# A change to a kernel

A Trainium2 kernel in raw Bass. Each change is traced through the code before it is run; then its result is given, and at the end why.

## The inputs

From the reference program:

~~~python
D_MODEL = 1024
BATCH = 1
SEQ = 512
DEPTH = 1
GRID_W = 64
NA_HEADS = 8
NA_HEAD_DIM = 64
NA_WIDTH = NA_HEADS * NA_HEAD_DIM
NA_KH_MAX = 8
NA_KW = 16
HY_WIDTH = 512
HY_ORDER = 2
HY_SHORT_K = 3
HY_EMB_DIM = 33
HY_FILTER_HIDDEN = 64
HY_FAST_DECAY_PCT = 0.3
HY_SLOW_DECAY_PCT = 1.5
HY_DECAY_TARGET = 1e-2
N_DIR = 2
N_BRANCH = 2
D_FF = 2816
QKV_COLS = 3 * NA_WIDTH
HY_COLS = (HY_ORDER + 1) * HY_WIDTH
GATE_COLS = N_BRANCH * D_MODEL
IN_COLS = QKV_COLS + HY_COLS + GATE_COLS
DN_ALPHA = (2 * DEPTH) ** 0.25
DN_BETA = (8 * DEPTH) ** -0.25
LN_EPS = 1e-5
kernel_name = 'hybrid_na2d_hyena_macaron_deepnorm'
~~~

The reference program's inputs, by name, type and shape:

~~~text
x: float32 [1, 512, 1024]
ln1_g: float32 [1, 1024]
ln1_b: float32 [1, 1024]
ffn1_w1: float32 [1, 1024, 2816]
ffn1_w3: float32 [1, 1024, 2816]
ffn1_w2: float32 [1, 2816, 1024]
w_in: float32 [1, 1024, 5120]
b_gate: float32 [1, 2048]
na_rpb: float32 [1, 8, 15, 31]
hy_short_w: float32 [1, 3, 1536]
hy_short_b: float32 [1, 1536]
hy_filt_w1: float32 [1, 33, 64]
hy_filt_b1: float32 [1, 64]
hy_filt_w2: float32 [1, 64, 64]
hy_filt_b2: float32 [1, 64]
hy_filt_w3: float32 [1, 64, 2048]
hy_filt_b3: float32 [1, 2048]
hy_filt_freq: float32 [1, 64]
hy_bias: float32 [1, 2, 512]
w_pa: float32 [1, 512, 1024]
w_pb: float32 [1, 512, 1024]
w_out: float32 [1, 1024, 1024]
ln2_g: float32 [1, 1024]
ln2_b: float32 [1, 1024]
ffn2_w1: float32 [1, 1024, 2816]
ffn2_w3: float32 [1, 1024, 2816]
ffn2_w2: float32 [1, 2816, 1024]
ln3_g: float32 [1, 1024]
ln3_b: float32 [1, 1024]
~~~

## The kernel

This version passes the check below. Parts that the changes do not touch are left out, as marked.

~~~python
from contextlib import ExitStack
import numpy as np
import concourse.bass as bass
from concourse import mybir
F32 = mybir.dt.float32
F32R = mybir.dt.float32r
ALU = mybir.AluOpType
ACT = mybir.ActivationFunctionType
AX = mybir.AxisListType
P = 128
D_MODEL, SEQ, D_FF = 1024, 512, 2816
GRID_W, KW, KH = 64, 16, 8
ROWS = SEQ // GRID_W
HEADS, HEAD_DIM = 8, 64
HY_WIDTH, HY_ORDER, EMB, HID = 512, 2, 33, 64
DEPTH = 1
ALPHA = (2 * DEPTH) ** 0.25
LN_EPS = 1e-5
DT = D_MODEL // P
FT = D_FF // P
CT = HY_WIDTH // P
TT = SEQ // P
HALF = SEQ // 2
UP_W = DT * P
DOWN_K = FT // 2
DOWN_W = DOWN_K * P
SLOTS = 4
UP_UNITS, DOWN_UNITS = 2 * FT, 2 * DT
FFN_UNITS = UP_UNITS + DOWN_UNITS
FFN_SLOTS = UP_UNITS + 2 * DOWN_UNITS
U_HYENA, U_Q, U_K, U_V, U_MIX, U_OUT = 0, 3 * CT, 4 * CT, 5 * CT, 6 * CT, 6 * CT + 3 * DT
MIX_UNITS = U_OUT + DT
RESIDUAL_TILES = DT
C_LN = 0
C_GATE = C_LN + 6 * DT
C_SW = C_GATE + 2 * DT
C_SB = C_SW + 9 * CT
C_HB = C_SB + 3 * CT
N_PARAM = C_HB + HY_ORDER * CT
SEG = (KH - 1) * (2 * KW - 1) + 2 * KW
BLOCKS = GRID_W // KW
KEYS = 2 * P
MASKED = -1e30
MAGIC = 1.5 * 2 ** 23
TWO_PI_PARTS = (6.28125, 0.0019350051879882812, 3.019916050561733e-07)
class Steps:
    def __init__(self, eng, sem):
        self.eng, self.sem, self.n, self.turn, self.first = eng, sem, 0, None, 0
    def then(self, ins):
        ins.then_inc(self.sem, 1)
        self.n += 1
        self.eng.wait_ge(self.sem, self.n if self.turn is None else self.turn + self.n)
    def loop(self, i, per_turn):
        self.turn, self.first, self.per_turn = i * per_turn, self.n, per_turn
    def end(self, turns):
        assert self.n - self.first == self.per_turn, (self.n - self.first, self.per_turn)
        self.n = self.first + turns * self.per_turn
        self.turn = None
def build(nc, xT, params, up1, down1, mix_units, up2, down2, ident, dft, feat, filt1, filt2, filt_cols,
          filt3, decay, rpb_seg, na_mask, out):
    with ExitStack() as ctx:
        base = (nc.sbuf_base + 63) // 64 * 64
        KB = 1024
        def at(name, shape, dt, offset):
            return nc.alloc_sbuf_tensor_at(name, shape, dt, offset=base + offset)
        def sem(name):
            return ctx.enter_context(nc.semaphore(name))
        x_hi = at("x_hi", [P, DT, SEQ], F32R, 0)
        x_lo = at("x_lo", [P, DT, SEQ], F32R, 16 * KB)
        ring_hi = at("ring_hi", [P, SLOTS * UP_W], F32R, 32 * KB)
        ring_lo = at("ring_lo", [P, SLOTS * UP_W], F32R, 48 * KB)
        raw = at("raw", [P, 2, DOWN_W], F32, 64 * KB)
        fixed = 64 * KB + 2 * DOWN_W * 4
        par = at("par", [P, N_PARAM], F32, fixed)
        mean_of = at("mean_of", [P, P], F32, fixed + 512)
# ... lines 76 to 82 left out
        R = fixed + 3712 + 576
# ... lines 84 to 87 left out
        h_lo = at("h_lo", [P, FT, SEQ], F32R, R + 60 * KB)
        squares = at("squares", [P, 2, SEQ], F32, R + 104 * KB)
        rstd = at("rstd", [P, SEQ], F32, R + 108 * KB)
        y_sum = at("y_sum", [P, SEQ], F32, R + 110 * KB)
        shift = at("shift", [P, SEQ], F32, R + 112 * KB)
        square_sum = at("square_sum", [P, SEQ], F32, R + 114 * KB)
        offset_sq = at("offset_sq", [P, SEQ], F32, R + 116 * KB)
        feat_sb = at("feat_sb", [EMB, SEQ], F32, R + 118 * KB)
        hid1 = at("hid1", [HID, SEQ], F32, R + 120 * KB)
        arg = at("arg", [HID, SEQ], F32, R + 122 * KB)
        hid = at("hid", [HID + 1, SEQ], F32, R + 124 * KB)
        turns = at("turns", [HID, SEQ], F32, R + 126 * KB)
        z0 = at("z0", [P, CT, SEQ], F32, R)
# ... lines 101 to 140 left out
        ps = [ctx.enter_context(nc.psum_tensor(f"ps{n}", [P, SEQ], F32)) for n in range(8)]
        MEAN, VAR = ps[6], ps[7]
        raw_loaded = [sem("raw_loaded0"), sem("raw_loaded1")]
        x_loaded = [sem(f"x_loaded{n}") for n in range(4)]
        small_loaded, filt_loaded = sem("small_loaded"), sem("filt_loaded")
        mixer_loaded, na_loaded, stored = sem("mixer_loaded"), sem("na_loaded"), sem("stored")
        unit_hi, unit_lo, ring_freed = sem("unit_hi"), sem("unit_lo"), sem("ring_freed")
        mean_set = sem("mean_set")
        x_hi_ready, x_ready = sem("x_hi_ready"), sem("x_ready")
        up_freed, gate_ready = sem("up_freed"), sem("gate_ready")
        h_hi_ready, h_ready = sem("h_hi_ready"), sem("h_ready")
        res_freed = sem("res_freed")
        y_summed, shift_mm, shifted, c_summed = sem("y_summed"), sem("shift_mm"), sem("shifted"), sem("c_summed")
        squared, square_added, mean_ready, var_ready = (
            sem("squared"), sem("square_added"), sem("mean_ready"), sem("var_ready"))
        offset_ready, var_eps, std_ready = sem("offset_ready"), sem("var_eps"), sem("std_ready")
        scaled, final_ready = sem("scaled"), sem("final_ready")
        dve_step, pool_step, act_step = sem("dve_step"), sem("pool_step"), sem("act_step")
        hid_mm, arg_ready, hid_ready, ones_row = sem("hid_mm"), sem("arg_ready"), sem("hid_ready"), sem("ones_row")
        dft_hi_ready, dft_ready = sem("dft_hi_ready"), sem("dft_ready")
        proj_freed, pad_ready, conv_ready = sem("proj_freed"), sem("pad_ready"), sem("conv_ready")
        w_f3_ready, filt_mm, taps_made, taps_hi_ready, taps_ready = (
# ... lines 163 to 179 left out
        SHIFT_TILES = 4
        SHIFT_AFTER = (6, 5, 6)
        UNIT0 = {"ffn1": 0, "mix": FFN_UNITS, "ffn2": FFN_UNITS + MIX_UNITS}
        SLOT0 = {"ffn1": 0, "mix": FFN_SLOTS, "ffn2": FFN_SLOTS + MIX_UNITS}
        def pad_of(n):
            return u_pad1 if n >= 8 and n % 2 == 0 else u_pad
        AHEAD = 3
        def used(phase, slots):
            return SLOTS + SLOT0[phase] + slots
        block = ctx.enter_context(nc.Block())
        @block.sync
        def _(sp):
            for q in range(4):
                sp.dma_start(y[:, 2 * q:2 * q + 2, :], xT[:, 2 * q:2 * q + 2, :]).then_inc(x_loaded[q], 16)
                if q < 2:
                    sp.dma_start(raw[:, q, 0:UP_W], up1[q]).then_inc(raw_loaded[q], 16)
            sp.dma_start(par[:], params).then_inc(small_loaded, 16)
            sp.dma_start(eye[:], ident).then_inc(small_loaded, 16)
            sp.dma_start(feat_sb[:], feat).then_inc(filt_loaded, 16)
            sp.dma_start(w_f1[:], filt1).then_inc(filt_loaded, 16)
            sp.dma_start(w_f2[:], filt2).then_inc(filt_loaded, 16)
            sp.dma_start(f_cols[:], filt_cols).then_inc(filt_loaded, 16)
            def units(src, width, n, first):
                with sp.Fori(0, n // 2) as i:
                    for s in range(2):
                        sp.wait_ge(unit_lo, i * 2 + (first + s - 1))
                        sp.dma_start(raw[:, s, 0:width], src[i * 2 + s]).then_inc(raw_loaded[s], 16)
            def ffn(up, down, u0):
                skip = 2 if u0 == 0 else 0
                units(up[skip:], UP_W, UP_UNITS - skip, u0 + skip)
                units(down, DOWN_W, DOWN_UNITS, u0 + UP_UNITS)
            ffn(up1, down1, 0)
            u0 = UNIT0["mix"]
            units(mix_units[0:4], UP_W, 4, u0)
            sp.wait_ge(ring_freed, used("ffn1", FFN_SLOTS))
            sp.dma_start(dft_raw[:], dft).then_inc(mixer_loaded, 16)
            sp.dma_start(w_f3[:], filt3).then_inc(mixer_loaded, 16)
            sp.dma_start(decay_sb[:], decay).then_inc(mixer_loaded, 16)
            units(mix_units[4:U_MIX], UP_W, U_MIX - 4, u0 + 4)
            sp.wait_ge(spec_made, 8)
            sp.dma_start(seg_sb[:], rpb_seg).then_inc(na_loaded, 16)
            sp.dma_start(mask_sb[:], na_mask).then_inc(na_loaded, 16)
            units(mix_units[U_MIX:], UP_W, MIX_UNITS - U_MIX, u0 + U_MIX)
            ffn(up2, down2, UNIT0["ffn2"])
            for d in range(DT):
                sp.wait_ge(final_ready, d + 1)
                sp.dma_start(out[:, d, :], y[:, d, :]).then_inc(stored, 16)
            sp.wait_ge(stored, 16 * DT)
        @block.gpsimd
        def _(pool):
            pool.sem_inc(ring_freed, SLOTS)
            def split(slot, width, raw_slot, unit):
                hi = ring_hi[:, slot * UP_W:slot * UP_W + width]
                lo = ring_lo[:, slot * UP_W:slot * UP_W + width]
                pool.wait_ge(unit_hi, unit + 1)
                pool.tensor_tensor(lo, raw[:, raw_slot, 0:width], hi.bitcast(F32), ALU.subtract
                                   ).then_inc(unit_lo, 1)
            def square_adds(n):
                for d in range(1, DT - 1):
                    pool.wait_ge(squared, n * DT + d + 1)
                    other = squares[:, 0, :] if d == 1 else square_sum[:]
                    if d > 1:
                        pool.wait_ge(square_added, n * (DT - 2) + d - 1)
                    pool.tensor_tensor(square_sum[:], other, squares[:, d % 2, :], ALU.add
                                       ).then_inc(square_added, 1)
            def up_units(n, unit0):
                with pool.Fori(0, n // SLOTS) as i:
                    for s in range(SLOTS):
                        split(s, UP_W, s % 2, i * SLOTS + (unit0 + s))
            def down_units(unit0):
                with pool.Fori(0, DOWN_UNITS // 2) as i:
                    for s in range(2):
                        split(2 * s, DOWN_W, s, i * 2 + (unit0 + s))
            up_units(UP_UNITS, 0)
            down_units(UP_UNITS)
            square_adds(0)
            u0 = UNIT0["mix"]
            mix_lo_done = [0]
            def mix_lo(n):
                while mix_lo_done[0] <= n:
                    m = mix_lo_done[0]
                    split(m % SLOTS, UP_W, m % 2, u0 + m)
                    mix_lo_done[0] += 1
            def energy_tile(n):
                t, sq = n % TT, tap_sq[n % 2]
                pool.wait_ge(taps_hi_ready, 2 * n + 2)
                if t == 0 and n:
                    pool.wait_ge(energy_mm, 1)
                for way in range(2):
                    if t == 0 and way == 0:
                        continue
                    first = sq[:, 0, :] if t == 0 else energy[:]
                    if not (n == 0 and way == 1):
                        pool.wait_ge(energy_ready, 2 * n + way - 1 - (n // TT))
                    pool.tensor_tensor(energy[:], first, sq[:, way, :], ALU.add).then_inc(energy_ready, 1)
            def sin_terms(o, kt):
                zs = spec_z[:, kt, 1]
                if kt == 0:
                    pool.wait_ge(spec_freed, 12 + 4 * o)
                if o or kt:
                    pool.wait_ge(spec_made, 2 * (2 * o + kt))
                pool.tensor_tensor(prod[1][:], zs, spec_k[o][:, kt, 1], ALU.mult).then_inc(sin_products, 1)
                pool.tensor_tensor(zs, zs, spec_k[o][:, kt, 0], ALU.mult).then_inc(sin_products, 1)
            mix_lo(3)
            pool.wait_ge(mixer_loaded, 48)
            pool.wait_ge(dft_hi_ready, 1)
            pool.tensor_tensor(dft_lo[:], dft_raw[:], dft_hi[:].bitcast(F32), ALU.subtract).then_inc(dft_ready, 1)
            for n in range(2 * TT):
                mix_lo(AHEAD + (n if n <= TT else (n + TT) // 2))
                energy_tile(n)
# ... lines 290 to 295 left out
            mix_lo(U_MIX + 3)
            pool.wait_ge(na_loaded, 32)
            pool.wait_ge(gated, 2 * CT)
            for h in range(HEADS):
                if h >= 2:
                    pool.wait_ge(scored, 2 * (h - 1))
                pos = 0
                for c0, cols in ((8, 8), (8, 8), (16, 16), (0, 16), (16, 16), (0, 16), (16, 8), (16, 8)):
# ... lines 304 to 307 left out
                        "p (r c) -> p r c", r=ROWS)
                    last = pool.tensor_tensor(there(bias_sb[:, h % 2]), seg, there(mask_sb[:]), ALU.add)
                    pos += w
                last.then_inc(bias_ready, 1)
            up_units(MIX_UNITS - U_MIX - 4, u0 + U_MIX + 4)
            square_adds(1)
            up_units(UP_UNITS, UNIT0["ffn2"])
            down_units(UNIT0["ffn2"] + UP_UNITS)
            square_adds(2)
        @block.tensor
        def _(pe):
            def mm3(out_ps, lhs_hi, lhs_lo, rhs_hi, rhs_lo, start, stop, **kw):
                pe.matmul(out_ps, lhs_hi, rhs_hi, start=start, stop=False, **kw)
                pe.matmul(out_ps, lhs_hi, rhs_lo, start=False, stop=False, **kw)
                return pe.matmul(out_ps, lhs_lo, rhs_hi, start=False, stop=stop, **kw)
            def tile_of(slot, k):
                a = slot * UP_W + k * P
                return ring_hi[:, a:a + P], ring_lo[:, a:a + P]
            def unit_times(slot, out_ps, mov_hi, mov_lo, tiles=DT, first=0, start=True, stop=True):
                for k in range(tiles):
                    w_hi, w_lo = tile_of(slot, k + first)
                    last = mm3(out_ps, w_hi, w_lo, mov_hi(k), mov_lo(k), start and k == 0,
                               stop and k == tiles - 1)
                return last
            x_tile = (lambda k: x_hi[:, k, :], lambda k: x_lo[:, k, :])
            def first_pair(unit0, x_count):
                for s in range(2):
                    pe.wait_ge(unit_lo, unit0 + s + 1)
                for k in range(DT):
                    pe.wait_ge(x_ready, x_count + k + 1)
                    for s in range(2):
                        w_hi, w_lo = tile_of(s, k)
                        last = mm3(ps[s][:], w_hi, w_lo, x_hi[:, k, :], x_lo[:, k, :], k == 0, k == DT - 1)
                        if k == DT - 1:
                            last.then_inc(ring_freed, 1)
            def ffn_up(f, unit0, x_count):
                def turn(i, parts_of_turn):
                    for s in parts_of_turn:
                        if s % 2 == 0:
                            pe.wait_ge(up_freed, i * 2 + (f * FT + s // 2 + 1))
                        pe.wait_ge(unit_lo, i * SLOTS + (unit0 + s + 1))
                        unit_times(s, ps[s][:], *x_tile).then_inc(ring_freed, 1)
                pe.wait_ge(up_freed, f * FT + 1)
                first_pair(unit0, x_count)
                turn(0, (2, 3))
                with pe.Fori(1, FT // 2) as i:
                    turn(i, range(SLOTS))
            def ffn_down(f, r0, unit0):
                def out_tile(p, i=0):
                    pe.wait_ge(res_freed, i * 2 + (r0 + p + 1))
                    for half in range(2):
                        pe.wait_ge(unit_lo, i * 4 + (unit0 + 2 * p + half + 1))
                        for k in range(DOWN_K):
                            j = half * DOWN_K + k
# ... lines 362 to 372 left out
                if f == 0:
                    pe.wait_ge(hid_ready, 1)
                    pe.matmul(ps[7][0:HID, :], w_f2[:], hid1[:], start=True, stop=True).then_inc(hid_mm, 1)
                out_tile(DT - 2)
                out_tile(DT - 1)
            def shift_sum(n):
                pe.wait_ge(y_summed, n + 1)
                pe.matmul(MEAN[:], mean_of[:], y_sum[:], start=True, stop=True).then_inc(shift_mm, 1)
            def layer_norm(n):
                pe.wait_ge(c_summed, n + 1)
                pe.matmul(MEAN[:], mean_of[:], y_sum[:], start=True, stop=False)
                pe.wait_ge(res_freed, 2 + (n + 1) * DT)
                pe.matmul(MEAN[:], mean_of[:], y[:, DT - 1, :], start=False, stop=True).then_inc(mean_ready, 1)
                pe.wait_ge(square_added, (n + 1) * (DT - 2))
                pe.matmul(VAR[:], mean_of[:], square_sum[:], start=True, stop=False)
                pe.wait_ge(squared, (n + 1) * DT)
                pe.matmul(VAR[:], mean_of[:], squares[:, 1, :], start=False, stop=True).then_inc(var_ready, 1)
            pe.wait_ge(mean_set, 3)
            ffn_up(0, 0, 0)
            pe.wait_ge(filt_loaded, 64)
            pe.matmul(ps[7][0:HID, :], w_f1[:], feat_sb[:], start=True, stop=True).then_inc(hid_mm, 1)
            ffn_down(0, 0, UP_UNITS)
            layer_norm(0)
            u0 = UNIT0["mix"]
            def project(n):
                pe.wait_ge(proj_freed, n + 1)
                pe.wait_ge(unit_lo, u0 + n + 1)
                unit_times(n % SLOTS, ps[n % 2][:], *x_tile).then_inc(ring_freed, 1)
            def filter_tile(n):
                o, t = n // TT, n % TT
                if n >= 2:
                    pe.wait_ge(taps_made, n - 1)
                if n == TT:
                    pe.wait_ge(spec_freed, 4)
                tokens = hid[:, t * P:(t + 1) * P]
                for way in range(2):
                    col = (way * HY_ORDER + o) * HY_WIDTH
                    last = pe.matmul(ps[2 + 2 * (n % 2) + way][:], tokens, w_f3[:, col:col + HY_WIDTH],
                                     start=True, stop=True)
                last.then_inc(filt_mm, 1)
            def spectrum(v0, src, kinds):
                for kt in range(2):
                    for rs in range(2):
                        v = v0 + 2 * kt + rs
                        if v - v0 >= 2:
                            pe.wait_ge(spec_freed, v - 1)
                        for odd in range(2):
                            for t in range(2):
                                hi, lo = (w[:, 2 * rs + odd, t, kt * P:(kt + 1) * P] for w in (dft_hi, dft_lo))
                                s_hi, s_lo = src(rs, 2 * odd + t)
                                last = mm3(ps[2 + 2 * rs + odd][:], hi, lo, s_hi, s_lo, t == 0, t == 1)
                        last.then_inc(spec_mm, 1)
            taps = lambda rs, t: (taps_hi[:, rs, t, :], taps_lo[:, rs, t, :])
            z_of = lambda rs, t: (zy_hi[:, t, :], zy_lo[:, t, :])
            def energy_sum(o):
                pe.wait_ge(energy_ready, (2 * TT - 1) * (o + 1))
                for c in range(CT):
                    last = pe.matmul(ps[7][:, o * CT + c:o * CT + c + 1], energy[:, c * P:(c + 1) * P], mean_of[:, 0:1],
                                     start=True, stop=True)
                last.then_inc(energy_mm, 1)
            def turn_z(o):
                for t in range(TT):
                    if t >= 2:
                        pe.wait_ge(z_ready, o * TT + t - 1)
                    if o == 0 and t == 1:
                        pe.wait_ge(energy_eps, 1)
                    for c in range(CT):
                        last = pe.transpose(ps[6 + t % 2][:, c * P:(c + 1) * P],
                                            parts[o][:, c, t * P:(t + 1) * P], eye[:])
                    last.then_inc(zt_ready, 1)
# ... lines 443 to 483 left out
            FILL = (((7, 8, 9), (10,), (11,)), ((12, 13, 14), (15,), (16, 17, 18, 19)))
# ... lines 485 to 524 left out
            def turn_probs(h):
                for j in range(2):
                    pe.wait_ge(prob_ready, 2 * h + j + 1)
                    if h >= 1:
                        pe.wait_ge(pt_ready, 2 * (h - 1) + j + 1)
                    for n in range(4):
                        last = pe.transpose(ps[4 + j][:, n * P:(n + 1) * P],
                                            probs[:, h % 3, 2 * j + n // 2, (n % 2) * P:(n % 2 + 1) * P], eye[:])
                    last.then_inc(pt_mm, 1)
# ... lines 534 to 590 left out
        def _(act):
            def split_x(pairs):
                for q in pairs:
                    act.wait_ge(x_loaded[q], 16)
                    for d in (2 * q, 2 * q + 1):
                        act.activation(x_hi[:, d, :], y[:, d, :], ACT.Copy).then_inc(x_hi_ready, 1)
            def unit_hi_of(width, slot, raw_slot, nth_load, slots_taken):
                act.wait_ge(raw_loaded[raw_slot], nth_load * 16)
                act.wait_ge(ring_freed, slots_taken)
                act.activation(ring_hi[:, slot * UP_W:slot * UP_W + width], raw[:, raw_slot, 0:width],
                               ACT.Copy).then_inc(unit_hi, 1)
            def up_hi(phase, n, i=0):
                unit_hi_of(UP_W, n % SLOTS, n % 2, i * 2 + (UNIT0[phase] // 2 + n // 2 + 1),
                           i * 4 + (SLOT0[phase] + n + 1))
            def down_hi(phase, n, i=0):
                unit_hi_of(DOWN_W, 2 * (n % 2), n % 2, i + ((UNIT0[phase] + UP_UNITS) // 2 + n // 2 + 1),
                           i * 4 + (SLOT0[phase] + UP_UNITS + 2 * (n + 1)))
            mix_hi_done = [0]
            def mix_hi(n):
                while mix_hi_done[0] <= min(n, MIX_UNITS - 1):
                    up_hi("mix", mix_hi_done[0])
                    mix_hi_done[0] += 1
            def ffn_up(f):
                phase = ("ffn1", "ffn2")[f]
                def tile(j, p, i):
                    act.wait_ge(ring_freed, i * 4 + used(phase, 2 * j + 2))
                    act.activation(act_gate[p], ps[2 * p][:], ACT.Silu).then_inc(gate_ready, 1)
                    act.wait_ge(up_freed, i * 2 + (2 + f * FT + j + 1))
                    act.activation(h_hi[:, i * 2 + j, :], h_prod[p], ACT.Copy).then_inc(h_hi_ready, 1)
                with act.Fori(0, FT // 2 - 1) as i:
                    for p in range(2):
                        up_hi(phase, 2 * p + AHEAD, i)
                        up_hi(phase, 2 * p + AHEAD + 1, i)
                        tile(p, p, i)
                up_hi(phase, UP_UNITS - 1)
                tile(FT - 2, 0, 0)
                down_hi(phase, 0)
                tile(FT - 1, 1, 0)
                down_hi(phase, 1)
                if f == 0:
                    act.wait_ge(arg_ready, 1)
                    act.activation(hid1[:], arg[:], ACT.Sin).then_inc(hid_ready, 1)
                with act.Fori(0, DOWN_UNITS // 2 - 1) as i:
                    for s in range(2):
                        down_hi(phase, 2 + s, i)
                if f == 0:
                    act.wait_ge(arg_ready, 2)
                    act.activation(hid[0:HID, :], arg[:], ACT.Sin).then_inc(hid_ready, 1)
            def layer_norm(n, last):
                for d in range(DT):
                    if d < SHIFT_AFTER[n]:
                        act.wait_ge(shifted, sum(SHIFT_AFTER[:n]) + d + 1)
                    else:
                        act.wait_ge(res_freed, 2 + n * DT + d + 1)
                    if d >= 2:
                        act.wait_ge(square_added, n * (DT - 2) + max(d - 2, 1))
                    act.activation(squares[:, d % 2, :], y[:, d, :], ACT.Square).then_inc(squared, 1)
                    if d == DT - 2:
                        act.activation(one[:], mean_of[:, 0:1], ACT.Sqrt)
                        if n == 0:
                            mix_hi(1)
                        if n == 1:
                            up_hi("ffn2", 0)
                            up_hi("ffn2", 1)
                act.wait_ge(mean_ready, n + 1)
                act.activation(offset_sq[:], MEAN[:], ACT.Square).then_inc(offset_ready, 1)
                act.wait_ge(var_eps, n + 1)
                act.activation(rstd[:], rstd[:], ACT.Sqrt).then_inc(std_ready, 1)
                if n == 0:
                    mix_hi(3)
                if n == 1:
                    up_hi("ffn2", 2)
                for d in range(DT):
                    b = par[:, (2 * n + 1) * DT + d:(2 * n + 1) * DT + d + 1]
                    act.wait_ge(scaled, n * DT + d + 1)
                    if last:
                        act.activation(y[:, d, :], y[:, d, :], ACT.Identity, bias=b).then_inc(final_ready, 1)
                    else:
                        act.activation(x_hi[:, d, :], y[:, d, :], ACT.Identity, bias=b).then_inc(x_hi_ready, 1)
            split_x((0,))
            up_hi("ffn1", 0)
            split_x((1,))
            up_hi("ffn1", 1)
            split_x((2, 3))
            up_hi("ffn1", 2)
            ffn_up(0)
            act.wait_ge(small_loaded, 32)
            layer_norm(0, False)
            act.wait_ge(mixer_loaded, 48)
            act.activation(dft_hi[:], dft_raw[:], ACT.Copy).then_inc(dft_hi_ready, 1)
            act.wait_ge(mean_set, 3)
            def pad_part(n):
# ... lines 683 to 688 left out
                act.wait_ge(ring_freed, used("mix", n + 1))
                act.activation(pad_of(n)[:, 1:SEQ + 1], ps[n % 2][:], ACT.Copy).then_inc(pad_ready, 1)
                act.activation(parts[part][:, c, :].rearrange("p (two s) -> p s two", two=2),
                               ps[n % 2][:].rearrange("p (s two) -> p s two", two=2), ACT.Identity,
# ... lines 693 to 696 left out
            def by_group(dst, bank):
                act.activation(dst[:, 0:P].rearrange("p (s r w) -> p s r w", s=2, w=8),
                               bank.rearrange("p (r s w) -> p s r w", s=8, w=8)[:, 0:8:7], ACT.Copy)
                return act.activation(dst[:, P:].rearrange("p (g r w) -> p g r w", g=3, w=KW),
                                      bank.rearrange("p (r w) -> p r w", w=GRID_W)[:, :, 8:56].rearrange(
                                          "p r (g w) -> p g r w", w=KW), ACT.Copy)
            def tap_hi(n):
                act.wait_ge(taps_made, n + 1)
                if n == TT:
                    act.wait_ge(spec_mm, 4)
                if n >= 2:
                    act.wait_ge(energy_ready, 2 * (n - 1) - 1 - (n - 2) // TT)
                act.activation(taps_hi[:, :, n % TT, :], tap_pm[n % 2][:], ACT.Copy).then_inc(taps_hi_ready, 1)
                act.activation(tap_sq[n % 2][:], tap_pm[n % 2][:], ACT.Square).then_inc(taps_hi_ready, 1)
            def spec_evac(v0):
                for v in range(v0, v0 + 4):
                    act.wait_ge(spec_mm, v + 1)
                    if v >= 1:
                        act.wait_ge(spec_freed, v)
                    act.activation(half_spec[:], ps[2 + 2 * (v % 2)][:], ACT.Copy).then_inc(spec_half, 1)
# ... lines 717 to 728 left out
            def product_hi(o, kt):
                for rs in range(2):
                    act.wait_ge(spec_made, 4 * o + 2 * kt + rs + 1)
                    if kt:
                        act.wait_ge(inv_mm, 2 * o + rs + 1)
                    act.activation(zy_hi[:, 2 * rs:2 * rs + 2, :], spec_z[:, kt, rs], ACT.Copy
                                   ).then_inc(spec_hi_ready, 1)
            def take_qk(n):
                m = n - 3 * CT
                mix_hi(n + AHEAD)
                act.wait_ge(ring_freed, used("mix", n + 1))
                if m < CT:
                    act.activation(qT[:, m, :].rearrange("p (b r w) -> p b r w", r=ROWS, w=KW),
                                   ps[n % 2][:].rearrange("p (r b w) -> p b r w", r=ROWS, w=KW),
                                   ACT.Copy).then_inc(qk_ready, 1)
                else:
                    by_group(kT[:, m - CT, :], ps[n % 2][:]).then_inc(qk_ready, 1)
                act.wait_ge(qk_ready, m + 1)
                act.sem_inc(proj_freed, 1)
# ... lines 748 to 778 left out
            def exp_scores(h):
                act.wait_ge(max_ready, h + 1)
                for b in range(BLOCKS):
                    last = act.activation(probs[:, h % 3, b, :], probs[:, h % 3, b, :], ACT.Exp,
                                          bias=neg_max[:, h, b:b + 1], accum_out=row_sum[:, h, b:b + 1])
                    last.then_inc(exp_ready, 1)
# ... lines 785 to 815 left out
        def _(dve):
# ... lines 817 to 825 left out
            def ffn_up(f):
                with dve.Fori(0, FT // 2) as i:
                    for p in range(2):
                        dve.wait_ge(gate_ready, i * 2 + (f * FT + p + 1))
                        dve.tensor_tensor(h_prod[p], act_gate[p], ps[2 * p + 1][:], ALU.mult
                                          ).then_inc(up_freed, 1)
                        dve.wait_ge(h_hi_ready, i * 2 + (f * FT + p + 1))
                        dve.tensor_tensor(h_lo[:, i * 2 + p, :], h_prod[p], h_hi[:, i * 2 + p, :].bitcast(F32),
                                          ALU.subtract).then_inc(h_ready, 1)
            def residual(r0, scale, phase, slot0, slots):
                n = r0 // RESIDUAL_TILES
                S = SHIFT_AFTER[n]
                for d in range(DT):
                    if d < S:
# ... lines 840 to 847 left out
                        elif 1 < d < SHIFT_TILES:
                            last = dve.tensor_tensor(y_sum[:], y_sum[:], y[:, d, :], ALU.add)
                            if d < SHIFT_TILES - 1:
                                step.then(last)
                            else:
                                last.then_inc(y_summed, 1)
                                if n == 0:
                                    sin_argument(1)
                    if d == S - 1:
                        dve.wait_ge(shift_mm, n + 1)
                        step.then(dve.tensor_scalar(shift[:], MEAN[:], DT / SHIFT_TILES, None, ALU.mult))
                        for e in range(S, DT):
                            dve.scalar_tensor_tensor(y[:, e, :], x_hi[:, e, :].bitcast(F32), scale, shift[:],
                                                     ALU.mult, ALU.subtract)
                        for e in range(S):
                            dve.tensor_tensor(y[:, e, :], y[:, e, :], shift[:], ALU.subtract).then_inc(shifted, 1)
                        dve.wait_ge(shifted, sum(SHIFT_AFTER[:n + 1]))
                        for e in range(S, DT):
                            last = dve.scalar_tensor_tensor(y[:, e, :], x_lo[:, e, :].bitcast(F32), scale,
                                                            y[:, e, :], ALU.mult, ALU.add)
                        step.then(last)
                        step.then(dve.tensor_tensor(y_sum[:], y[:, 0, :], y[:, 1, :], ALU.add))
                        for e in range(2, S):
                            step.then(dve.tensor_tensor(y_sum[:], y_sum[:], y[:, e, :], ALU.add))
                    if d >= S:
                        dve.wait_ge(ring_freed, used(phase, slot0 + (d + 1) * slots))
                        dve.tensor_tensor(y[:, d, :], y[:, d, :], ps[4 + d % 2][:], ALU.add).then_inc(res_freed, 1)
                        if d < DT - 1:
                            dve.wait_ge(res_freed, 2 + r0 + d + 1)
                            last = dve.tensor_tensor(y_sum[:], y_sum[:], y[:, d, :], ALU.add)
                            if d == DT - 2:
                                last.then_inc(c_summed, 1)
                            else:
                                step.then(last)
            def layer_norm(n, eps, last):
                def centre(d):
                    step.then(dve.tensor_tensor(y[:, d, :], y[:, d, :], MEAN[:], ALU.subtract))
                dve.wait_ge(squared, (n + 1) * DT)
                dve.wait_ge(offset_ready, n + 1)
                for d in range(2):
                    centre(d)
                dve.wait_ge(var_ready, n + 1)
                dve.scalar_tensor_tensor(rstd[:], VAR[:], eps, offset_sq[:], ALU.add, ALU.subtract
                                         ).then_inc(var_eps, 1)
                for d in range(2, 4):
                    centre(d)
                dve.wait_ge(std_ready, n + 1)
                step.then(dve.reciprocal(rstd[:], rstd[:]))
                def low(d):
                    dve.wait_ge(x_hi_ready, (n + 1) * DT + d + 1)
                    b = par[:, (2 * n + 1) * DT + d:(2 * n + 1) * DT + d + 1]
                    dve.scalar_tensor_tensor(x_lo[:, d, :], y[:, d, :], b, x_hi[:, d, :].bitcast(F32),
                                             ALU.add, ALU.subtract).then_inc(x_ready, 1)
                for d in range(DT):
                    g = par[:, 2 * n * DT + d:2 * n * DT + d + 1]
                    dve.scalar_tensor_tensor(y[:, d, :], y[:, d, :], g, rstd[:], ALU.mult, ALU.mult
                                             ).then_inc(scaled, 1)
                    if d + 4 < DT:
                        centre(d + 4)
                    if d >= 1 and not last:
                        low(d - 1)
                if not last:
                    low(DT - 1)
            def sin_argument(n):
                dve.wait_ge(filt_loaded, 64)
                dve.wait_ge(hid_mm, n + 1)
                step.then(dve.tensor_scalar(arg[:], ps[7][0:HID, :], f_cols[:, n:n + 1], f_cols[:, 2:3],
                                            ALU.add, ALU.mult))
                step.then(dve.tensor_scalar(turns[:], arg[:], float(1 / (2 * np.pi)), MAGIC, ALU.mult, ALU.add))
                step.then(dve.tensor_scalar(turns[:], turns[:], MAGIC, None, ALU.subtract))
                for part in TWO_PI_PARTS:
                    step.then(dve.scalar_tensor_tensor(arg[:], turns[:], -part, arg[:], ALU.mult, ALU.add))
                pi = 3.1415925
                dve.tensor_scalar(arg[:], arg[:], pi, -pi, ALU.min, ALU.max).then_inc(arg_ready, 1)
            for d in range(DT):
                dve.wait_ge(x_hi_ready, d + 1)
                dve.tensor_tensor(x_lo[:, d, :], y[:, d, :], x_hi[:, d, :].bitcast(F32), ALU.subtract
                                  ).then_inc(x_ready, 1)
            ffn_up(0)
            sin_argument(0)
            residual(0, 2 * ALPHA, "ffn1", UP_UNITS, 4)
            layer_norm(0, 4 * LN_EPS, False)
            def short_conv(n):
                part, c = n // CT, n % CT
                dst = parts[part][:, c, :].rearrange("p (two s) -> p s two", two=2)
                dve.wait_ge(pad_ready, 2 * n + 2)
                for tap in (0, 2):
                    col = C_SW + tap * 3 * CT + n
                    src = pad_of(n)[:, tap:tap + SEQ].rearrange("p (s two) -> p s two", two=2)
                    last = dve.scalar_tensor_tensor(dst, src, par[:, col:col + 1], dst, ALU.mult, ALU.add)
                    if tap == 0:
                        step.then(last)
                last.then_inc(conv_ready, 1)
            def sum_filters():
                dve.wait_ge(mixer_loaded, 48)
                w = HY_ORDER * HY_WIDTH
                step.then(dve.tensor_tensor(w_f3[:, 0:w], w_f3[:, 0:w], w_f3[:, w:], ALU.add))
                dve.scalar_tensor_tensor(w_f3[:, w:], w_f3[:, w:], -2.0, w_f3[:, 0:w], ALU.mult, ALU.add
                                         ).then_inc(w_f3_ready, 1)
# ... lines 947 to 961 left out
            def tap_low(n):
                dve.wait_ge(taps_hi_ready, 2 * n + 1)
                dve.tensor_tensor(taps_lo[:, :, n % TT, :], tap_pm[n % 2][:],
                                  taps_hi[:, :, n % TT, :].bitcast(F32), ALU.subtract).then_inc(taps_ready, 1)
            def kernel_energy():
                dve.wait_ge(energy_mm, 2)
                dve.tensor_scalar(kernel_scale[:].rearrange("p o c -> p (o c)"), ps[7][:, 0:HY_ORDER * CT],
                                  float(D_MODEL / 2 * SEQ ** 2), 1e-12 * SEQ ** 2, ALU.mult, ALU.add
                                  ).then_inc(energy_eps, 1)
            def spec_evac(v0, dst):
                for v in range(v0, v0 + 4):
                    kt, rs = (v - v0) // 2, v % 2
                    dve.wait_ge(spec_half, v + 1)
                    odd = ps[3 + 2 * rs][:]
                    dve.tensor_tensor(dst[:, kt, rs, 0, :], half_spec[:], odd, ALU.add)
                    if rs == 0:
                        last = dve.tensor_tensor(dst[:, kt, rs, 1, :], half_spec[:], odd, ALU.subtract)
                    else:
                        last = dve.tensor_tensor(dst[:, kt, rs, 1, :], odd, half_spec[:], ALU.subtract)
                    last.then_inc(spec_freed, 1)
# ... lines 982 to 1078 left out
            def softmax_back(h):
                dve.wait_ge(exp_ready, BLOCKS * (h + 1))
                step.then(dve.reciprocal(row_inv[:, h, :], row_sum[:, h, :]))
                for b in range(BLOCKS):
                    last = dve.tensor_scalar(probs[:, h % 3, b, :], probs[:, h % 3, b, :],
                                             row_inv[:, h, b:b + 1], None, ALU.mult)
                    if b % 2:
                        last.then_inc(prob_ready, 1)
            def ya_low(c):
                dve.wait_ge(ya_hi_ready, c + 1)
                dve.tensor_tensor(by_block(ya_lo, c), ps[6 + c % 2][:].rearrange(
                    "p (b r w) -> p b r w", b=BLOCKS, w=KW), by_block(ya_hi, c).bitcast(F32),
                    ALU.subtract).then_inc(ya_ready, 1)
# ... lines 1092 to 1114 left out
def _dft_tables():
    k = np.arange(HALF)[None, :]
    s = np.arange(HALF)[:, None]
    def angle(t):
        return np.pi * (((2 * k + 1) * t) % (4 * SEQ)) / (2 * SEQ)
    ce, se = np.cos(angle(2 * s)), np.sin(angle(2 * s))
    co, so = np.cos(angle(2 * s + 1)), np.sin(angle(2 * s + 1))
    tables = np.stack([ce, co, se, so, ce.T, se.T]).astype(np.float32)
    return np.ascontiguousarray(tables.reshape(6, 2, P, HALF).transpose(2, 0, 1, 3))
def _split_tokens():
    return np.concatenate([np.arange(0, SEQ, 2), np.arange(1, SEQ, 2)])
def _filter_features():
    t = np.linspace(0.0, 1.0, SEQ, dtype=np.float32)[:, None]
    bands = (EMB - 1) // 2
    w = (np.float32(2.0 * np.pi / SEQ) * np.arange(SEQ, dtype=np.float32))[:, None]
    f = np.linspace(1e-4, bands - 1, bands, dtype=np.float32)[None, :]
    z = np.concatenate([t, np.cos(f * w), -np.sin(f * w)], axis=-1).astype(np.float32)
    return np.ascontiguousarray(z[_split_tokens()].T)
def _decay():
    t = np.linspace(0.0, 1.0, SEQ, dtype=np.float32)[:, None]
    lo, hi = np.log(1e-2) / 1.5, np.log(1e-2) / 0.3
    deltas = np.abs(np.linspace(lo, hi, HY_WIDTH, dtype=np.float32))
    d = np.exp(-t * deltas).astype(np.float32)[_split_tokens()]
    return np.ascontiguousarray(d.reshape(TT, P, HY_WIDTH).transpose(1, 0, 2))
# ... lines 1139 to 1141 left out
    for b, first, second in ((0, (0, 56), (8, 16)), (1, (8, 16), (24, 32)), (3, (40, 48), (0, 56))):
# ... lines 1143 to 1153 left out
def _col_tiles(w, first, n):
    kt = w.shape[0] // P
    t = w[:, first:first + n * P].reshape(kt, P, n, P)
    return np.ascontiguousarray(t.transpose(2, 1, 0, 3)).reshape(n, P, kt * P)
def _up_units(w1, w3):
    return np.ascontiguousarray(np.stack([_col_tiles(w1, 0, FT), _col_tiles(w3, 0, FT)], axis=1)
                                ).reshape(UP_UNITS, P, UP_W)
def _down_units(w2):
    t = w2.reshape(2, DOWN_K, P, DT, P).transpose(3, 0, 2, 1, 4)
    return np.ascontiguousarray(t).reshape(DOWN_UNITS, P, DOWN_W)
def _mixer_units(w_in, w_pa, w_pb, w_out):
    a_w, h_w = 3 * HEADS * HEAD_DIM, 3 * HY_WIDTH
    ga, gb = _col_tiles(w_in, a_w + h_w, DT), _col_tiles(w_in, a_w + h_w + D_MODEL, DT)
    pab = np.concatenate([_col_tiles(w_pa, 0, DT), _col_tiles(w_pb, 0, DT)], axis=2)
    gates = np.stack([ga, gb, pab], axis=1).reshape(3 * DT, P, UP_W)
    return np.ascontiguousarray(np.concatenate([
        _col_tiles(w_in, a_w, 3 * CT), _col_tiles(w_in, 0, CT), _col_tiles(w_in, 512, CT),
        _col_tiles(w_in, 1024, CT), gates,
        _col_tiles(w_out, 0, DT)], axis=0))
def _bias_segments(rpb):
    flat = np.pad(rpb.reshape(HEADS, -1), ((0, 0), (8, 8)))
    out = np.empty((P, HEADS, SEG), np.float32)
    for rq in range(ROWS):
        for cq in range(KW):
            a = 8 + (KH - 1 - rq) * (2 * KW - 1) + (7 - cq)
            out[rq * KW + cq] = flat[:, a:a + SEG]
    return out
def _columns(v):
    return np.asarray(v).reshape(-1, P).T
def kernel(**inputs):
# ... lines 1184 to 1186 left out
    xT = np.ascontiguousarray(a["x"].T.reshape(DT, P, SEQ).transpose(1, 0, 2))
# ... lines 1188 to 1209 left out
    args = [nc.dram_tensor(n, v.shape, mybir.dt.from_np(v.dtype), kind="ExternalInput").ap()
            for n, v in arrays.items()]
    args.append(nc.dram_tensor("out_yT", (P, DT, SEQ), F32, kind="ExternalOutput").ap())
# ... lines 1213 to 1216 left out
~~~

## The check

Each version is built for the chip and then run in the instruction-level simulator with its race detector on. The run must end, and the outputs must be finite and agree with the reference within bounds. A version can fail by a data race, a semaphore race, a deadlock, NaN or inf, wrong values, a read of memory that it has not written, or a refusal by the build. The simulator fills memory that was never written with NaN and refuses most reads of bytes that still belong to an earlier tile.

## Change 1, to the kernel above

~~~diff
--- before.py
+++ after.py
@@ -91,6 +91,7 @@
         y_sum = at("y_sum", [P, SEQ], F32, R + 110 * KB)
         shift = at("shift", [P, SEQ], F32, R + 112 * KB)
         square_sum = at("square_sum", [P, SEQ], F32, R + 114 * KB)
+        mean_left = shift
         offset_sq = at("offset_sq", [P, SEQ], F32, R + 116 * KB)
         feat_sb = at("feat_sb", [EMB, SEQ], F32, R + 118 * KB)
         hid1 = at("hid1", [HID, SEQ], F32, R + 120 * KB)
@@ -153,6 +154,7 @@
         y_summed, shift_mm, shifted, c_summed = sem("y_summed"), sem("shift_mm"), sem("shifted"), sem("c_summed")
         squared, square_added, mean_ready, var_ready = (
             sem("squared"), sem("square_added"), sem("mean_ready"), sem("var_ready"))
+        centred = sem("centred")
         offset_ready, var_eps, std_ready = sem("offset_ready"), sem("var_eps"), sem("std_ready")
         scaled, final_ready = sem("scaled"), sem("final_ready")
         dve_step, pool_step, act_step = sem("dve_step"), sem("pool_step"), sem("act_step")
@@ -190,9 +192,9 @@
         @block.sync
         def _(sp):
             for q in range(4):
-                sp.dma_start(y[:, 2 * q:2 * q + 2, :], xT[:, 2 * q:2 * q + 2, :]).then_inc(x_loaded[q], 16)
                 if q < 2:
                     sp.dma_start(raw[:, q, 0:UP_W], up1[q]).then_inc(raw_loaded[q], 16)
+                sp.dma_start(y[:, 2 * q:2 * q + 2, :], xT[:, 2 * q:2 * q + 2, :]).then_inc(x_loaded[q], 16)
             sp.dma_start(par[:], params).then_inc(small_loaded, 16)
             sp.dma_start(eye[:], ident).then_inc(small_loaded, 16)
             sp.dma_start(feat_sb[:], feat).then_inc(filt_loaded, 16)
@@ -242,15 +244,23 @@
                         pool.wait_ge(square_added, n * (DT - 2) + d - 1)
                     pool.tensor_tensor(square_sum[:], other, squares[:, d % 2, :], ALU.add
                                        ).then_inc(square_added, 1)
-            def up_units(n, unit0):
-                with pool.Fori(0, n // SLOTS) as i:
+            def centre(n):
+                pool.wait_ge(offset_ready, 2 * n + 1)
+                pool.wait_ge(squared, (n + 1) * DT)
+                for d in range(DT // 2, DT):
+                    pool.tensor_tensor(y[:, d, :], y[:, d, :], mean_left[:], ALU.subtract).then_inc(centred, 1)
+            def up_units(n, unit0, first=0):
+                with pool.Fori(first, n // SLOTS) as i:
                     for s in range(SLOTS):
                         split(s, UP_W, s % 2, i * SLOTS + (unit0 + s))
             def down_units(unit0):
                 with pool.Fori(0, DOWN_UNITS // 2) as i:
                     for s in range(2):
                         split(2 * s, DOWN_W, s, i * 2 + (unit0 + s))
-            up_units(UP_UNITS, 0)
+            split(0, UP_W, 0, 0)
+            split(2, UP_W, 0, 2)
+            split(3, UP_W, 1, 3)
+            up_units(UP_UNITS, 0, first=1)
             down_units(UP_UNITS)
             square_adds(0)
             u0 = UNIT0["mix"]
@@ -280,6 +290,8 @@
                     pool.wait_ge(spec_made, 2 * (2 * o + kt))
                 pool.tensor_tensor(prod[1][:], zs, spec_k[o][:, kt, 1], ALU.mult).then_inc(sin_products, 1)
                 pool.tensor_tensor(zs, zs, spec_k[o][:, kt, 0], ALU.mult).then_inc(sin_products, 1)
+            mix_lo(1)
+            centre(0)
             mix_lo(3)
             pool.wait_ge(mixer_loaded, 48)
             pool.wait_ge(dft_hi_ready, 1)
@@ -311,9 +323,14 @@
                 last.then_inc(bias_ready, 1)
             up_units(MIX_UNITS - U_MIX - 4, u0 + U_MIX + 4)
             square_adds(1)
-            up_units(UP_UNITS, UNIT0["ffn2"])
+            for n in range(SLOTS):
+                if n == 2:
+                    centre(1)
+                split(n, UP_W, n % 2, UNIT0["ffn2"] + n)
+            up_units(UP_UNITS, UNIT0["ffn2"], first=1)
             down_units(UNIT0["ffn2"] + UP_UNITS)
             square_adds(2)
+            centre(2)
         @block.tensor
         def _(pe):
             def mm3(out_ps, lhs_hi, lhs_lo, rhs_hi, rhs_lo, start, stop, **kw):
@@ -331,13 +348,15 @@
                 return last
             x_tile = (lambda k: x_hi[:, k, :], lambda k: x_lo[:, k, :])
             def first_pair(unit0, x_count):
-                for s in range(2):
-                    pe.wait_ge(unit_lo, unit0 + s + 1)
-                for k in range(DT):
-                    pe.wait_ge(x_ready, x_count + k + 1)
+                for k0 in range(0, DT, 2):
                     for s in range(2):
-                        w_hi, w_lo = tile_of(s, k)
-                        last = mm3(ps[s][:], w_hi, w_lo, x_hi[:, k, :], x_lo[:, k, :], k == 0, k == DT - 1)
+                        if k0 == 0:
+                            pe.wait_ge(unit_lo, unit0 + s + 1)
+                        for k in (k0, k0 + 1):
+                            if s == 0:
+                                pe.wait_ge(x_ready, x_count + k + 1)
+                            w_hi, w_lo = tile_of(s, k)
+                            last = mm3(ps[s][:], w_hi, w_lo, x_hi[:, k, :], x_lo[:, k, :], k == 0, k == DT - 1)
                         if k == DT - 1:
                             last.then_inc(ring_freed, 1)
             def ffn_up(f, unit0, x_count):
@@ -381,10 +400,10 @@
             def layer_norm(n):
                 pe.wait_ge(c_summed, n + 1)
                 pe.matmul(MEAN[:], mean_of[:], y_sum[:], start=True, stop=False)
+                pe.wait_ge(square_added, (n + 1) * (DT - 2))
+                pe.matmul(VAR[:], mean_of[:], square_sum[:], start=True, stop=False)
                 pe.wait_ge(res_freed, 2 + (n + 1) * DT)
                 pe.matmul(MEAN[:], mean_of[:], y[:, DT - 1, :], start=False, stop=True).then_inc(mean_ready, 1)
-                pe.wait_ge(square_added, (n + 1) * (DT - 2))
-                pe.matmul(VAR[:], mean_of[:], square_sum[:], start=True, stop=False)
                 pe.wait_ge(squared, (n + 1) * DT)
                 pe.matmul(VAR[:], mean_of[:], squares[:, 1, :], start=False, stop=True).then_inc(var_ready, 1)
             pe.wait_ge(mean_set, 3)
@@ -633,9 +652,6 @@
                 with act.Fori(0, DOWN_UNITS // 2 - 1) as i:
                     for s in range(2):
                         down_hi(phase, 2 + s, i)
-                if f == 0:
-                    act.wait_ge(arg_ready, 2)
-                    act.activation(hid[0:HID, :], arg[:], ACT.Sin).then_inc(hid_ready, 1)
             def layer_norm(n, last):
                 for d in range(DT):
                     if d < SHIFT_AFTER[n]:
@@ -645,6 +661,9 @@
                     if d >= 2:
                         act.wait_ge(square_added, n * (DT - 2) + max(d - 2, 1))
                     act.activation(squares[:, d % 2, :], y[:, d, :], ACT.Square).then_inc(squared, 1)
+                    if n == 0 and d == SHIFT_AFTER[n] - 1:
+                        act.wait_ge(arg_ready, 2)
+                        act.activation(hid[0:HID, :], arg[:], ACT.Sin).then_inc(hid_ready, 1)
                     if d == DT - 2:
                         act.activation(one[:], mean_of[:, 0:1], ACT.Sqrt)
                         if n == 0:
@@ -653,6 +672,7 @@
                             up_hi("ffn2", 0)
                             up_hi("ffn2", 1)
                 act.wait_ge(mean_ready, n + 1)
+                act.activation(mean_left[:], MEAN[:], ACT.Copy).then_inc(offset_ready, 1)
                 act.activation(offset_sq[:], MEAN[:], ACT.Square).then_inc(offset_ready, 1)
                 act.wait_ge(var_eps, n + 1)
                 act.activation(rstd[:], rstd[:], ACT.Sqrt).then_inc(std_ready, 1)
@@ -667,11 +687,10 @@
                         act.activation(y[:, d, :], y[:, d, :], ACT.Identity, bias=b).then_inc(final_ready, 1)
                     else:
                         act.activation(x_hi[:, d, :], y[:, d, :], ACT.Identity, bias=b).then_inc(x_hi_ready, 1)
+            up_hi("ffn1", 0)
             split_x((0,))
-            up_hi("ffn1", 0)
-            split_x((1,))
             up_hi("ffn1", 1)
-            split_x((2, 3))
+            split_x((1, 2, 3))
             up_hi("ffn1", 2)
             ffn_up(0)
             act.wait_ge(small_loaded, 32)
@@ -851,8 +870,6 @@
                                 step.then(last)
                             else:
                                 last.then_inc(y_summed, 1)
-                                if n == 0:
-                                    sin_argument(1)
                     if d == S - 1:
                         dve.wait_ge(shift_mm, n + 1)
                         step.then(dve.tensor_scalar(shift[:], MEAN[:], DT / SHIFT_TILES, None, ALU.mult))
@@ -869,6 +886,8 @@
                         step.then(dve.tensor_tensor(y_sum[:], y[:, 0, :], y[:, 1, :], ALU.add))
                         for e in range(2, S):
                             step.then(dve.tensor_tensor(y_sum[:], y_sum[:], y[:, e, :], ALU.add))
+                        if n == 0:
+                            sin_argument(1)
                     if d >= S:
                         dve.wait_ge(ring_freed, used(phase, slot0 + (d + 1) * slots))
                         dve.tensor_tensor(y[:, d, :], y[:, d, :], ps[4 + d % 2][:], ALU.add).then_inc(res_freed, 1)
@@ -881,15 +900,15 @@
                                 step.then(last)
             def layer_norm(n, eps, last):
                 def centre(d):
-                    step.then(dve.tensor_tensor(y[:, d, :], y[:, d, :], MEAN[:], ALU.subtract))
+                    step.then(dve.tensor_tensor(y[:, d, :], y[:, d, :], mean_left[:], ALU.subtract))
+                dve.wait_ge(offset_ready, 2 * n + 1)
                 dve.wait_ge(squared, (n + 1) * DT)
-                dve.wait_ge(offset_ready, n + 1)
-                for d in range(2):
-                    centre(d)
+                centre(0)
+                dve.wait_ge(offset_ready, 2 * n + 2)
                 dve.wait_ge(var_ready, n + 1)
                 dve.scalar_tensor_tensor(rstd[:], VAR[:], eps, offset_sq[:], ALU.add, ALU.subtract
                                          ).then_inc(var_eps, 1)
-                for d in range(2, 4):
+                for d in range(1, DT // 2):
                     centre(d)
                 dve.wait_ge(std_ready, n + 1)
                 step.then(dve.reciprocal(rstd[:], rstd[:]))
@@ -899,11 +918,11 @@
                     dve.scalar_tensor_tensor(x_lo[:, d, :], y[:, d, :], b, x_hi[:, d, :].bitcast(F32),
                                              ALU.add, ALU.subtract).then_inc(x_ready, 1)
                 for d in range(DT):
+                    if d >= DT // 2:
+                        dve.wait_ge(centred, n * (DT // 2) + d - DT // 2 + 1)
                     g = par[:, 2 * n * DT + d:2 * n * DT + d + 1]
                     dve.scalar_tensor_tensor(y[:, d, :], y[:, d, :], g, rstd[:], ALU.mult, ALU.mult
                                              ).then_inc(scaled, 1)
-                    if d + 4 < DT:
-                        centre(d + 4)
                     if d >= 1 and not last:
                         low(d - 1)
                 if not last:
@@ -920,6 +939,11 @@
                 pi = 3.1415925
                 dve.tensor_scalar(arg[:], arg[:], pi, -pi, ALU.min, ALU.max).then_inc(arg_ready, 1)
             for d in range(DT):
+                if d == 2:
+                    dve.wait_ge(unit_lo, 1)
+                    dve.wait_ge(unit_hi, 2)
+                    dve.tensor_tensor(ring_lo[:, UP_W:2 * UP_W], raw[:, 1, 0:UP_W],
+                                      ring_hi[:, UP_W:2 * UP_W].bitcast(F32), ALU.subtract).then_inc(unit_lo, 1)
                 dve.wait_ge(x_hi_ready, d + 1)
                 dve.tensor_tensor(x_lo[:, d, :], y[:, d, :], x_hi[:, d, :].bitcast(F32), ALU.subtract
                                   ).then_inc(x_ready, 1)
~~~

### Trace

1. Hunks in order.
- `mean_left = shift`: alias of SBUF R+112K.
- New semaphore `centred`.
- SP: `raw` loads are issued before the `y` loads.
- Pool: new `centre(n)` on `y[:, 4..7]`. `up_units` gains `first`. ffn1 units 0, 2, 3 are split by Pool and unit 1 is dropped from it.
- Pool: `mix_lo(1); centre(0)`; ffn2 units 0 to 3 unrolled around `centre(1)`; `centre(2)` at the end.
- PE: `first_pair` reordered over `ps[0]`, `ps[1]`; VAR's first matmul moved ahead of MEAN's second.
- ACT: second `Sin` moved into `layer_norm`; copy MEAN to `mean_left` with `offset_ready`; the opening `split_x`/`up_hi` order changed.
- DVE: `sin_argument(1)` moved later; centring reads `mean_left` for d 0..3 only; waits on `centred`; unit 1's low part computed at d == 2, with `unit_lo` +1.

2. `mean_left`: who still reads `shift`? In `residual`, DVE reads it for e in S..7, then for e < S with `shifted`. ACT writes it after `mean_ready >= n+1`, which PE raises after `res_freed >= 2+(n+1)*8`. DVE waits for its own full `shifted` count and then on `step` for later work, before those `res_freed` increments. The e in S..7 subtractions are also read by the following `x_lo` pass, whose last instruction is stepped. The next write by DVE, in residual n+1, follows `scaled`, itself after `centred` 4 per norm and DVE's own stepped centres. This closes.

3. `offset_ready` now gets two per norm, both from ACT. DVE waits 2n+1 for `mean_left` and 2n+2 for `offset_sq`; Pool waits 2n+1. For n = 0, 1, 2: 1/2, 3/4, 5/6. Increments come from one FIFO engine, so the counts name the right instructions.

4. Pool centring: tiles 4..7, `centred` 4 per norm. DVE waits `n*4 + d-4+1`: n=0 gives 1..4, n=2 gives 9..12. Tile y[7] is also read by PE's MEAN matmul, but `offset_ready` follows `mean_ready`. ACT's squares reads are covered by `squared >= (n+1)*8`. All operands are SBUF fp32, so Pool may run it.

5. Could `centre(0)` block Pool? ACT does `mix_hi(1)` at d=6, needing SP loads gated on `unit_lo`; Pool runs `mix_lo(1)` first. ACT's `mix_hi(3)` comes later, and Pool's `mix_lo(3)` follows `centre(0)`. For ffn2, ACT does units 0, 1 at d=6 and unit 2 after `std_ready`; Pool splits 0, 1, centres, then splits 2. Orders agree, with no cycle.

6. Moved sine. DVE runs it at d = 5 (S = 6), needing `hid_mm >= 2`, which PE gives before tile 6; tiles 0..5 need only earlier `res_freed` values. ACT waits `arg_ready >= 2` after square 5, whose `shifted >= 6` is already raised; DVE does not wait for ACT there. `ps[7]` is read before DVE's d = 6 add; the moved VAR matmul needs `square_added >= 6`, hence `squared >= 7`, hence that add. PE therefore cannot overwrite `ps[7]` early. The two accumulation groups are in different banks, 6 and 7.

7. `first_pair`: k0 = 0, 2, 4, 6. At k0=0, s=0 it waits `unit_lo >= unit0+1`, then `x_ready` 1, 2; s=1 waits `unit_lo >= unit0+2`. The last trip raises `ring_freed` for s=0 and s=1 at k=7. Each bank starts at k=0 and stops at k=7. Coverage holds, provided `unit_lo` 2 means unit 1.

8. That proviso concerns ffn1, where two engines now count `unit_lo`. Pool: `split(0, UP_W, 0, 0)` waits `unit_hi >= 1` and raises one; `split(2, UP_W, 0, 2)` waits `unit_hi >= 3` and raises one. DVE: `dve.wait_ge(unit_lo, 1)`, `dve.wait_ge(unit_hi, 2)`, subtract from `raw[:, 1]`, `.then_inc(unit_lo, 1)`. DVE's own wait puts it after Pool's unit 0. Is Pool's unit 2 held behind DVE's unit 1?

9. Trace what `unit_hi` 3 needs. ACT `up_hi("ffn1", 2)`: `raw_loaded[0] >= 32` and `ring_freed >= 3`. Pool's opening `sem_inc(ring_freed, SLOTS)` gives 4. The second load of raw slot 0 is SP's, i=0, s=0: `unit_lo >= 0 + (2+0-1) = 1`, met by Pool's unit 0 alone. ACT's preceding `split_x((1,2,3))` waits only on `x_loaded`, and its preceding `up_hi("ffn1", 1)` only on the first load of slot 1 and `ring_freed >= 2`. No DVE increment lies on this path. Pool has no `unit_lo` wait of its own in `split`.

10. So the legal orders of increments are Pool 0, DVE 1, Pool 2 and also Pool 0, Pool 2, DVE 1. Waits for the value 2: PE's `pe.wait_ge(unit_lo, unit0 + s + 1)` with s=1, and SP's i=0, s=1, `0 + (2+1-1) = 2`. Either can be met by Pool's unit 2 instead of DVE's unit 1. Then PE would read `ring_lo[:, UP_W:2*UP_W]` not yet written, and SP would load unit 3 over `raw[:, 1]` still being read by DVE.

11. Does some other wait close it? DVE at d == 2 comes after `x_hi_ready` 1 and 2, which orders DVE behind ACT, not ACT or Pool behind DVE. PE's `x_ready >= 2` before its s=1 wait orders only DVE's d = 0, 1, which precede the unit 1 subtraction. PE's `x_ready >= 3` comes at k0=2, after the s=1 matmuls of k=0, 1. SP has no `x_ready` wait. Timing probably lets DVE go first, since unit 2 needs a further DMA and more ACT copies, but no semaphore says so. In the parent all `unit_lo` increments came from Pool alone, so a value named one unit.

12. Later values: 3 needs all of Pool 0, DVE 1 and Pool 2, unless Pool's unit 3 stands in, which again hangs on SP's ambiguous wait for 2. From 4 on, Pool's loop at i=1 gives units 4..7 and the totals agree.

13. Weighing: the norm, sine and PE reorders close. The two-producer count on `unit_lo` does not: its wait for 2 can be met by unordered increments of DVE and Pool. On the likely timing the data arrives in the intended order, so the detector should name the semaphore rather than the bytes. The data race on `raw[:, 1]` or `ring_lo` is the next possibility. The forecast is a semaphore race at the start of ffn1.

Verdict before the run: it fails with a semaphore race (chance of passing: 10 in 100).

### Result

The version failed with a semaphore race.

~~~text
SemaphoreRace: Pool (I-366) increments semaphore 112:unit_lo from 2 to 3 and is not ordered after SP (I-5698)'s wait for it >= 2, which can be met by DVE (I-4748) (incremented it to 2) and also by this update: on hardware the wait may pass after either.
~~~

## Trying a fix

Step 10 named this order. In the message, Pool I-366 is the unit 2 split, SP I-5698 the wait for 2, and DVE I-4748 the unit 1 increment. Pool must wait for `unit_lo` 2 before `split(2, UP_W, 0, 2)`, which protects SP's wait and PE's.

~~~diff
--- before.py
+++ after.py
@@ -259,4 +259,5 @@
                         split(2 * s, DOWN_W, s, i * 2 + (unit0 + s))
             split(0, UP_W, 0, 0)
+            pool.wait_ge(unit_lo, 2)
             split(2, UP_W, 0, 2)
             split(3, UP_W, 1, 3)
~~~

Before unit 2 only Pool's unit 0 and DVE's unit 1 can raise `unit_lo`, so the new wait orders every later increment behind both. DVE's subtraction needs `unit_hi` 2, `unit_lo` 1 and `x_hi_ready` 1 and 2, none of which needs Pool's unit 2, so no cycle arises. All totals stay the same. The remaining risk is a second fault in the centring or the moved sine, partly in left-out lines; steps 2 to 6 trace those as closed. Chance of passing: 86 in 100.

The patched version passed the check.

The pass confirms that `pool.wait_ge(unit_lo, 2)` removes the reported race and that no second fault hid behind it in this check; the patched version was not run on a chip. The wait cures the fault. It gives up only the freedom of Pool's unit 2 split to run before or beside DVE's unit 1 subtraction. The norm, sine and matmul hunks passed only together, so none is proven alone.

## Why change 1 failed

The deciding rule comes from the message: an increment that is not ordered after a wait must not be able to meet it in place of the one meant. Before the change Pool alone raised `unit_lo`, in unit order, so each value named one unit.

By the code, a chip is exposed as well if Pool wins: SP may load unit 3 over `raw[:, 1]` while DVE still needs it, and PE's wait for 2 may pass before `ring_lo[:, UP_W:2*UP_W]` is written. That order was not run.

The trace in hindsight. The forecast was right. Steps 8 to 10 decided it, and they hold: they found both increment orders and SP's wait for 2. The result answers the question in step 8, whether Pool's unit 2 is held behind DVE: it is not. It also agrees with step 11's guess that DVE goes first. The PE wait for the same value is not in the message and remains a reading of the code. The possible data race on `raw[:, 1]` or `ring_lo` in step 13 has the same root, and the patched version closes it by the same wait. Step 6 leans on the partly left-out `ffn_down` and `residual`; the patched version keeps those edits and passes in the simulator.

To carry over. When one unit of a counted stream is handed to a second engine, check each wait on the shared semaphore: the next increment, made by the other engine, must be ordered either after that wait or after the increments it is meant to count, the moved one included. Starting from a later load does not by itself give either order.
